# A change to a kernel

A Trainium2 kernel in raw Bass for eight cores. Each change is traced through the code before it is run; then its result is given, and at the end why.

## The inputs

From the reference program:

~~~python
D_MODEL = 2048
BATCH = 1
SEQ = 8192
DEPTH = 1
DEC_BATCH = 4
DEC_SEQ = 2048
HEAD_DIM = 128
N_HEADS_A = 8
N_KV_A = 2
N_HEADS_B = 8
D_A = N_HEADS_A * HEAD_DIM
D_KV_A = N_KV_A * HEAD_DIM
D_B = N_HEADS_B * HEAD_DIM
D_MIX = D_A + D_B
D_IN = D_A + 2 * D_KV_A + D_A + 4 * D_B
N_META = 16
GRID_W = 64
WIN_R_MAX = 8
WIN_C = 16
Q_BLOCK = 128
ROPE_THETA = 10000.0
EPS = 1e-6
def setup_inputs(seed: int = 0) -> dict:
    key = jax.random.key(seed)
    ks = jax.random.split(key, 12)
    f32 = jnp.float32
    return {
        "x_prompt": jax.random.normal(ks[0], (BATCH, SEQ, D_MODEL), f32),
        "x_sample": jax.random.normal(ks[1], (DEC_BATCH, DEC_SEQ, D_MODEL), f32),
        "meta_tokens": jax.random.normal(ks[2], (N_META, D_MODEL), f32),
        "norm_w": 1.0 + 0.02 * jax.random.normal(ks[3], (DEPTH, D_MODEL), f32),
        "w_in": jax.random.normal(ks[4], (DEPTH, D_MODEL, D_IN), f32) * D_MODEL ** -0.5,
        "q_norm_a": 1.0 + 0.02 * jax.random.normal(ks[5], (DEPTH, HEAD_DIM), f32),
        "k_norm_a": 1.0 + 0.02 * jax.random.normal(ks[6], (DEPTH, HEAD_DIM), f32),
        "q_norm_b": 1.0 + 0.02 * jax.random.normal(ks[7], (DEPTH, HEAD_DIM), f32),
        "k_norm_b": 1.0 + 0.02 * jax.random.normal(ks[8], (DEPTH, HEAD_DIM), f32),
        "rpb": 0.1 * jax.random.normal(ks[9], (DEPTH, N_HEADS_B, 2 * WIN_R_MAX - 1, 2 * WIN_C - 1), f32),
        "w_out": jax.random.normal(ks[10], (DEPTH, D_MIX, D_MODEL), f32) * D_MIX ** -0.5,
    }
~~~

## The kernel

This version passes the check below. Parts that the changes do not touch are left out, as marked.

~~~python
import contextlib
import numpy as np
import concourse.bass as bass
import concourse.mybir as mybir
from concourse.bass_utils import run_bass_kernel_spmd
F32 = mybir.dt.float32
BF16 = mybir.dt.bfloat16
ACT = mybir.ActivationFunctionType
ALU = mybir.AluOpType
AX = mybir.AxisListType
D = 2048
HD = 128
NEG = -30000.0
EPS = 1e-6
NCORES = 8
META = 12
G_QA, G_ZA, G_QB, G_KB, G_VB, G_ZB, G_OUT = 0, 6, 10, 14, 18, 22, 26
C_KV = 1024
SEQS = (
    {"tag": "p", "slots": 12, "own": 2, "nk": 64, "cls": (0, 1, 2, 2, 2, 2, 3, 4), "ncls": 5,
     "kts": [list(range(b, b + 5)) for b in range(8)]},
    {"tag": "s", "slots": 10, "own": 0, "nk": 16, "cls": (0, 1, 2, 2, 2, 2, 2, 2), "ncls": 3,
# ... lines 23 to 25 left out
    def __init__(self):
        self.steps, self.cnt, self.n = [], {}, {}
    def num(self, name):
        self.n[name] = self.n.get(name, 0) + 1
        return self.n[name] - 1
    def get(self, name):
        return self.cnt.get(name, 0)
    def add(self, kind, it, **incs):
        s = dict(it)
        s["kind"], s["at"] = kind, dict(self.cnt)
        for name, by in incs.items():
            self.cnt[name] = self.cnt.get(name, 0) + by
        self.steps.append(s)
def pipe(items, stages):
    n = len(items)
    for t in range(n + max(d for d, _ in stages)):
        for d, fn in stages:
            if 0 <= t - d < n:
                fn(items[t - d])
        yield
def vpos(seq, c):
    return (c + 51) % 64 if c < seq["nk"] else 64
def make_plan():
    P = Plan()
    groups = []
    for _ in SEQS:
        for hp in range(4):
# ... lines 53 to 56 left out
    def cast(g):
        P.add("cast", {"g": g}, dcast=16)
        cast_at[g] = P.get("dcast")
    hold = [True]
    def issue():
        if len(loaded) < len(groups):
            i = len(loaded) % (4 if len(loaded) < 4 else 2)
            g = groups[len(loaded)]
            P.add("wl", {"g": g, "slot": i, "cast": cast_at.get(g)}, **{f"dw{i}": 16})
            loaded.append((i, P.get(f"dw{i}")))
    used = [0]
    def next_w(g):
        while not hold[0] and len(loaded) < used[0] + 2 and len(loaded) < len(groups):
            issue()
        assert groups[used[0]] == g
        used[0] += 1
        return loaded[used[0] - 1]
# ... lines 74 to 76 left out
    def load(it):
        if it.get("src"):
            it["x"] = P.num("x")
            P.add("load", {**it, "bias_free": free["pr"][0]}, **{f"dxf{it['x'] % 2}": 16})
    def sq(it):
        if it.get("src"):
            P.add("sq", {**it, "pv_free": r_free[0]["pv"] if "vt" in it else P.get("pv")}, xst=3)
    def sc(it):
        if it.get("src"):
            P.add("sc", it, xb=1)
    def tr(it):
        if it.get("src"):
            it["pair"] = P.num("pair") % 2
            P.add("tr", it, xtr=1)
            it["xtr"] = P.get("xtr")
    def trev_a(it):
        if it.get("src"):
            P.add("trev", {**it, "chunks": (0, 8)})
            it["chunks"] = (8, 16)
    def trev(it):
        if it.get("src"):
            P.add("trev", {**it, "pfree": it.get("pfree", P.get("proj"))}, **{f"pr{it['pair']}": 1})
            xT[it["slot"]] = (f"pr{it['pair']}", P.get(f"pr{it['pair']}"))
    def pj(it):
        if it.get("first"):
            it["grp"]["w"] = next_w(it["grp"]["g"])
        it["pu"] = P.num("u") % 2
        P.add("pj", {**it, "w": it["grp"]["w"], "xT": xT.get(it.get("slot"))}, proj=1)
        it["proj"] = P.get("proj")
    def ev(it):
        pu = it["pu"]
        if it["what"] == "qk":
            it["k"] = P.num("k")
        if it["what"] == "z":
            P.add("zev", it, **{f"ev{pu}": 1})
        else:
            P.add("ev", it, **{f"ev{pu}": 1})
        it["ev"] = (f"ev{pu}", P.get(f"ev{pu}"))
    def rope(it):
        if it.get("rope"):
            it["r"] = P.num("rope") % 4
            it["bex_free"] = r_free[0]["bex"]
            P.add("rope", it, **{f"drope{it['r']}": 16})
            it["rope_at"] = P.get(f"drope{it['r']}")
    def kst(it):
        if it["what"] == "qk":
            P.add("kst", it, qst=4, qp={0: 1, 1: 4}.get(it["g"], 0))
            it["qst"], it["qp"] = P.get("qst"), P.get("qp")
    def qtok(it):
        if it["what"] == "qk":
            P.add("qtok", it, qr=1 if it["g"] == 0 else 0, qt=1)
    def qtr(it):
        if it["what"] == "qk":
            P.add("qtr", it, ttr=1)
            it["ttr"] = P.get("ttr")
    def qcp(it):
        if it["what"] == "qk":
            P.add("qcp", it, tcp=1)
    def kv(it):
        it["pu"] = P.num("u") % 2
        it["k"] = P.num("k")
        it["r_free"] = dict(r_free[0] if it["t"] < 13 else P.cnt)
        for name in ("sc", "pv", "xtr", "asc"):
            it["r_free"][name] = it["r_free"].get(name, 0)
        P.add("kv", {**it, "xT": xT[it["slot"]]}, proj=1)
        it["proj"] = P.get("proj")
    def vev(it):
        P.add("vev", it, vev=1)
        it["vev"] = P.get("vev")
    def kev(it):
        P.add("kev", it, **{f"ev{it['pu']}": 1})
        it["ev"] = (f"ev{it['pu']}", P.get(f"ev{it['pu']}"))
    marks = {"out": 0, "aproj": 0}
    r_free = [{}]
    free = {"sc": [0, 0], "pv": [0, 0], "xtr": [0, 0], "pr": [(0, 0), (0, 0)]}
    def bproj(seq, hp, by_tile=False):
        P.add("ones_b", {"hp": hp, "pv_at": P.get("pv")})
        own, n = seq["own"], seq["slots"]
        items = []
        for name, g, slots in (("KBT", G_KB, list(range(n)) + [META]), ("VBE", G_VB, list(range(n)) + [META]),
                               ("QTB", G_QB, range(own, own + 8)), ("ZGB", G_ZB, range(own, own + 8))):
            grp = {"g": g + hp}
            for i, slot in enumerate(slots):
                items.append({"dst": name, "slot": slot, "grp": grp, "first": i == 0, "hp": hp, "j": i if name[0] in "QZ" else slot,
                              "what": {"K": "qk", "Q": "qk", "V": "v", "Z": "z"}[name[0]], "g": {"K": 3, "Q": 2}.get(name[0], 0) if name[0] in "KQ" else None,
                              "sc_free": free["sc"][hp % 2], "pv_free": free["pv"][hp % 2], "xtr_free": free["xtr"][hp % 2]})
        if by_tile:
            n = seq["slots"] + 1
            items = [it for pair in zip(items[:n], items[n:2 * n]) for it in pair] + items[2 * n:]
            yield from pipe(items, [(6, qtr), (0, pj), (4, qtok), (1, ev), (1, kst), (6, qcp)])
            return
        yield from pipe(items, [(3, qtr), (0, pj), (1, ev), (1, kst), (2, qtok), (3, qcp)])
    def bias(seq, hp):
        P.add("bias", {"hp": hp, "tag": seq["tag"], "ncls": seq["ncls"], "pr": free["pr"][hp % 2], "out": marks["out"]}, **{f"dbias{hp % 2}": 16})
    def battn(seq, hp, gen, inside, after):
        items = [{"b": b, "hl": hl, "hp": hp, "cls": seq["cls"][b], "kts": [META] + seq["kts"][b], "q": b} for b in range(8) for hl in range(2)]
        ready = {"dbias": P.get(f"dbias{hp % 2}"), "tcp": P.get("tcp"), "z": (P.get("ev0"), P.get("ev1"))}
        pv0 = P.get("pv")
        for n, it in enumerate(items):
            it.update(ready)
            it["pv_free"] = pv0 + max(0, n - 2)
        def bs(it):
            it["pair"] = P.num("pair") % 2
            it["i"] = P.num("b")
            P.add("bs", it, sc=1)
            it["sc"] = P.get("sc")
        def badd(it):
            P.add("badd", it, **{f"pr{it['pair']}": 1})
            it["add"] = (f"pr{it['pair']}", P.get(f"pr{it['pair']}"))
        def bexp(it):
            P.add("bexp", it, bex=1)
            it["bex"] = P.get("bex")
        def bpv(it):
            P.add("bpv", it, pv=1)
            it["pv"] = P.get("pv")
        def bfin(it):
            P.add("bfin", it, rl=1, og=1)
        done = 0
        for n, _ in enumerate(pipe(items, [(0, bs), (0, badd), (0, bexp), (1, bpv), (1, bfin)])):
            want = min(inside, (n + 1) * inside // 16)
            for _ in range(want - done):
                next(gen, None)
            done = want
        for _ in range(after):
            next(gen, None)
        free["sc"][hp % 2], free["pv"][hp % 2] = P.get("sc"), P.get("pv")
        free["pr"][hp % 2] = (P.get("pr0"), P.get("pr1"))
        o = {"src": "ZGB", "hp": hp, "pair": P.num("pair") % 2, "pfree": marks["out"]}
        P.add("tr", {**o, "og": P.get("og")}, xtr=1)
        o["xtr"] = P.get("xtr")
        P.add("trev", o, **{f"pr{o['pair']}": 1})
        free["xtr"][hp % 2] = P.get("xtr")
    def kvphase(seq):
        nk = seq["nk"]
        items = []
        for t in range(nk + 1):
            it = {"t": t, "np": 128 if t < nk else 16, "what": "qk", "g": 1, "dst": "KAT", "tag": seq["tag"], "rope": (seq["tag"], t), "vt": vpos(seq, t)}
            if t == nk and seq["tag"] == "p":
                it.update(src=("p", META), slot=10 + t % 2, plain=True)
            elif t == nk:
                it["slot"] = META
            elif seq["tag"] == "p":
                it.update(src=("xall", t), slot=10 + t % 2, plain=True)
            elif t < 10:
                it["slot"] = t
            else:
                it.update(src=("rest", t - 10), slot=8 + t % 2)
            items.append(it)
        yield from pipe(items, [(0, load), (3, tr), (5, vev), (3, trev), (5, kev), (2, rope), (5, kst), (2, sc), (1, sq), (6, qtok),
                                (7, qtr), (7, qcp), (4, kv)])
    def aproj(seq):
        P.add("qrope", {"tag": seq["tag"]}, gq=1)
        items = []
        for what, g in (("qk", G_QA), ("z", G_ZA)):
            for hp in range(4):
                grp = {"g": g + hp}
                for j in range(8):
                    items.append({"dst": "QTA" if what == "qk" else "ZGA", "slot": seq["own"] + j, "j": j, "grp": grp, "first": j == 0, "hp": hp,
                                  "what": what, "g": 0, "tag": seq["tag"], "rope": False})
        yield from pipe(items, [(4, qtr), (0, pj), (1, ev), (3, qtok), (1, kst), (4, qcp)])
    def aattn(seq):
        nk = seq["nk"]
        begin = {"begin": {name: P.get(name) for name in ("tcp", "og", "ev0", "pr0", "pr1")}}
        units = []
        for h in range(8):
            for qc in range(2):
                for u in range(nk // 3 + 1):
                    units.append({"h": h, "qc": qc, "u": u, "cs": list(range(3 * u, min(3 * u + 3, nk + 1))), "nk": nk, "end": u == nk // 3, **begin})
        def score(it):
            it["i"] = P.num("a")
            it["tri"] = P.num("tri") % 2
            P.add("as", it, asc=1)
            it["asc"] = P.get("asc")
            P.add("aexp", it, **{f"tx{it['tri']}": 1})
            it["exp"] = (f"tx{it['tri']}", P.get(f"tx{it['tri']}"))
        def apv(it):
            P.add("apv", it, pv=1)
            if it["end"]:
                P.add("aoev", {**it, "pv": P.get("pv"), "e": P.num("oe") % 2}, oev=1, rl=1, og=1)
        todo = [g for g in groups[26:34] + groups[34:50] + groups[50:58] if g not in cast_at] if seq["tag"] == "p" else []
        for n, _ in enumerate(pipe(units, [(0, score), (2, apv)])):
            if todo and n % 11 == 1:
                cast(todo.pop(0))
        for h2 in range(4):
            o = {"src": "OGA", "h2": h2, "pair": P.num("pair") % 2}
            P.add("tr", {**o, "og": P.get("og")}, xtr=1)
            o["xtr"] = P.get("xtr")
            P.add("trev", {**o, "pv_at": P.get("pv")}, **{f"pr{o['pair']}": 1})
    def outproj(seq):
        ot = (P.get("pr0"), P.get("pr1"))
        items = []
        for n in range(8):
            grp = {"g": G_OUT + n}
            for j in range(8):
                items.append({"what": "out", "grp": grp, "first": j == 0, "j": j, "n": n, "tag": seq["tag"], "own": seq["own"], "ot": ot})
        def xres(it):
            it["y"] = P.num("y") % 4
            P.add("xres", it, **{f"dxr{it['y']}": 16})
            it["xres"] = P.get(f"dxr{it['y']}")
        def yst(it):
            P.add("yst", it, **{f"dout{it['y']}": 16})
        yield from pipe(items, [(4, ev), (4, yst), (0, xres), (3, pj)])
    def norms(seq, ticks=1):
        slots = list(range(seq["slots"])) + ([META] if seq["tag"] == "p" else [])
        items = [{"src": (seq["tag"], s), "slot": s, "pfree": marks["aproj"]} for s in slots]
        if ticks == 1:
            yield from pipe(items, [(0, load), (3, tr), (3, trev), (2, sc), (1, sq)])
        else:
            spread = [it if n == 0 else {} for it in items for n in range(ticks)]
            yield from pipe(spread, [(8, tr), (8, trev_a), (9, trev), (6, sc), (4, sq), (0, load)])
    for seq in SEQS:
        p = seq["tag"] == "p"
        gen = bproj(seq, 0, p)
        if p:
            for i, _ in enumerate(norms(seq)):
                if i == 6:
                    P.add("rpb", {}, dcr=16)
                if i == 8:
                    issue()
                    issue()
                    hold[0] = False
                if i >= 4:
                    next(gen)
                    next(gen)
        bias(seq, 0)
        for _ in gen:
            pass
        if p:
            P.add("wkv", {}, dwk=16)
            P.add("shift", {}, sh=4)
        n = seq["slots"] + 1
        for hp in range(3):
            bias(seq, hp + 1)
            gen = bproj(seq, hp + 1)
            battn(seq, hp, gen, 2 * n + 8, 2)
            for _ in gen:
                pass
            if p and hp == 1:
                P.add("wsc", {}, wsc=1)
        P.add("qrld", {"tag": seq["tag"], "row_free": P.get("proj")}, dqr=16)
        r_free[0] = dict(P.cnt)
        gen = kvphase(seq)
        battn(seq, 3, gen, 17, 0)
        for _ in gen:
            pass
        for _ in aproj(seq):
            pass
        marks["aproj"] = P.get("proj")
        aattn(seq)
        if seq["tag"] == "p":
            P.add("wkv", {}, dwk=16)
            gen = norms(SEQS[1], 4)
        else:
            gen = iter(())
        for _ in outproj(seq):
            next(gen, None)
        for _ in gen:
            pass
        marks["out"] = P.get("proj")
    return P
def build_program():
    P = make_plan()
    nc = bass.Bass("TRN2", target_bir_lowering=False)
    es = contextlib.ExitStack()
    def dram(name, shape, kind="ExternalInput", dt=F32):
        return nc.dram_tensor(name, list(shape), dt, kind=kind).ap()
# ... lines 343 to 350 left out
    wbf = nc.dram_tensor("wbf", [G_OUT + 8, 128, 16 * 256], BF16).ap()
# ... lines 352 to 356 left out
    with es:
        base = (nc.sbuf_base + 63) // 64 * 64
        cursor = [base]
        def place(name, shape, dt, offset=None):
            size = int(np.prod(shape[1:])) * (4 if dt == F32 else 2)
            if offset is None:
                offset = cursor[0]
                cursor[0] += (size + 31) // 32 * 32
            return nc.alloc_sbuf_tensor_at(name, list(shape), dt, offset=offset)
        def area(size):
            cursor[0] += (size + 31) // 32 * 32
            return cursor[0] - (size + 31) // 32 * 32
        identb = place("identb", [128, 128], BF16)
# ... lines 370 to 378 left out
        qt = [place(f"qt{i}", [128, 256], BF16) for i in range(2)]
# ... lines 380 to 382 left out
        QR = {"p": place("QRp", [128, 8, 2, 128], F32, o_xt), "s": place("QRs", [128, 8, 2, 128], F32, o_xt + 10 * 4096)}
        OTB = place("OTB", [128, 8, 1024], BF16)
        o_og = area(16384)
        OGA = place("OGA", [128, 8, 1024], BF16, o_og)
# ... lines 387 to 391 left out
        QTA = place("QTA", [128, 8, 1024], BF16, o_x)
        PT = [place(f"PT{i}", [128, 1536], BF16, o_x + 16384 + 3072 * i) for i in range(3)]
        PTB = [place(f"PTB{i}", [128, 768], BF16, o_x + 16384 + 1536 * i) for i in range(3)]
        o_r = area(66656)
        KAT = place("KAT", [128, 2, 8208], BF16, o_r)
        VAE = place("VAE", [128, 65, 2, 130], BF16, o_r + 32832)
        KBT = [place(f"KBT{i}", [128, 2, 13 * 128], BF16, o_r + 21760 * i) for i in range(2)]
        VBE = [place(f"VBE{i}", [128, 13, 2, 130], BF16, o_r + 21760 * i + 6656) for i in range(2)]
        QTB = [place(f"QTB{i}", [128, 2, 1024], BF16, o_r + 21760 * i + 13440) for i in range(2)]
        ZGB = [place(f"ZGB{i}", [128, 8, 256], BF16, o_r + 21760 * i + 17536) for i in range(2)]
        BIAS = [place("BIAS0", [128, 5, 2, 768], BF16, o_x), place("BIAS1", [128, 5, 2, 768], BF16, o_r + 43520)]
        OTA = place("OTA", [128, 8, 1024], BF16, o_r + 43520)
# ... lines 404 to 411 left out
        SB = [place(f"SB{i}", [128, 768], F32, o_g + 3072 * i) for i in range(2)]
        SB3 = [place(f"SB3_{i}", [128, 768], F32, o_r + 3584 + 3072 * i) for i in range(2)]
        PTB3 = [place(f"PTB3_{i}", [128, 768], BF16, o_r + 9728 + 1536 * i) for i in range(3)]
        OE = [place(f"OE{i}", [128, 2, 2, 129], F32, o_g + 2112 * i) for i in range(2)]
# ... lines 416 to 418 left out
        psA = es.enter_context(nc.psum_tensor("psA", [128, 6, 512], F32))
        psB = es.enter_context(nc.psum_tensor("psB", [128, 2, 512], F32))
        names = ["dcast", "dcr", "sh", "wsc", "dqr", "gq", "dc", "dcp", "ini", "iniA", "dwk", "xst", "xb", "xtr", "pr0", "pr1", "tx0", "tx1", "proj", "ev0", "ev1", "vev", "qst", "qp", "qr",
                 "qt", "ttr", "tcp", "sc", "bex", "pv", "rl", "og", "asc", "oev"]
        names += [f"{n}{i}" for n in ("dxf", "dbias") for i in range(2)] + [f"{n}{i}" for n in ("drope", "dxr", "dout", "dw") for i in range(4)]
        sem = {n: es.enter_context(nc.semaphore(n)) for n in names}
        class Engine:
            def __init__(self, e):
                self.e, self.passed = e, {}
            def wait_ge(self, name, value):
                if value > self.passed.get(name, 0):
                    self.passed[name] = value
                    self.e.wait_ge(sem[name], value)
        def proj_bank(pu):
            return psA[:, 5, :] if pu == 0 else psB[:, 0, :]
        def pair_bf(p):
            return psA[:, 2 * p:2 * p + 2, :].bitcast(BF16).rearrange("p a n -> p (a n)")
        def pair_f(p):
            return psA[:, 2 * p:2 * p + 2, :].rearrange("p a n -> p (a n)")
        psT = psB[:, 1, :].bitcast(BF16)
        psOB = psA[:, 4, 0:129]
        def pso(j):
            return psB[:, j // 2, (j % 2) * 256:(j % 2) * 256 + 129]
        def heads(t):
            return t.rearrange("p (h d) -> p h d", h=2)
        def rows(s):
            name, t = s["src"]
            src = {"xall": xall, "rest": xrest, "p": xloc["p"], "s": xloc["s"]}[name]
            return src[t * 128:(t + 1) * 128, :]
        def qk_dst(s):
            if s["dst"] == "KAT":
                return KAT[:, :, s["t"] * 128:s["t"] * 128 + s["np"]]
            j = s["j"]
            if s["dst"] == "QTA":
                return QTA[:, 2 * s["hp"]:2 * s["hp"] + 2, j * 128:(j + 1) * 128]
            return (KBT if s["dst"] == "KBT" else QTB)[s["hp"] % 2][:, :, j * 128:(j + 1) * 128]
        def sync_program():
# ... lines 456 to 458 left out
            for s in P.steps:
# ... lines 460 to 470 left out
                elif kind == "qrld":
                    sp.wait_ge("proj", s["row_free"])
                    SP.dma_start(out=QR[s["tag"]][:], in_=ropes[s["tag"] + "q"][0:8, :, :, :].rearrange("j p a d -> p j a d")).then_inc(sem["dqr"], 16)
                elif kind == "rope":
# ... lines 475 to 480 left out
                elif kind == "xres":
                    y, j, n = s["y"], s["j"], s["n"]
                    sp.wait_ge("qt", at("qt"))
                    sp.wait_ge("og", at("og"))
                    sp.wait_ge("ev0", at("ev0"))
                    sp.wait_ge("ev1", at("ev1"))
# ... lines 487 to 490 left out
        def pool_program():
            po, POOL = Engine(nc.gpsimd), nc.gpsimd
            POOL.dma_start(out=identb[:], in_=identd[:, :]).then_inc(sem["dcp"], 16)
            for s in P.steps:
                at = lambda n: s["at"].get(n, 0)
                kind = s["kind"]
                if kind == "wl":
                    po.wait_ge("proj", at("proj"))
                    src = w_grp
                    if s["cast"]:
                        po.wait_ge("dcast", s["cast"])
                        src = wbf
                    POOL.dma_start(out=ws[s["slot"]][:].rearrange("p c n -> p (c n)"), in_=src[s["g"], :, :]).then_inc(sem[f"dw{s['slot']}"], 16)
                elif kind == "cast":
                    po.wait_ge("asc", at("asc"))
# ... lines 506 to 510 left out
                elif kind == "bias":
# ... lines 512 to 514 left out
                    po.wait_ge("xb", at("xb"))
                    po.wait_ge("proj", s["out"])
                    po.wait_ge("sh", 4 if hp == 1 else 0)
                    dst = BIAS[hp % 2][:].rearrange("p c h n -> p (c h n)")[:, 0:s["ncls"] * 1536]
                    POOL.dma_start(out=dst, in_=biases[s["tag"]][hp, :, :, :].rearrange("p c n -> p (c n)")).then_inc(sem[f"dbias{hp % 2}"], 16)
                elif kind == "kst" and s["g"] == 0:
                    k, b = s["k"] % 3, s["k"] % 2
# ... lines 522 to 524 left out
                    sv = rq[:, s["j"], 1, :].rearrange("p (a s d) -> p a s d", a=2, s=2)
                    po.wait_ge(*s["ev"])
                    po.wait_ge("qt", s["k"] - 1)
                    po.wait_ge("gq", at("gq"))
                    for h2 in range(2):
                        POOL.tensor_tensor(out=ov[:, :, :, h2, :], in0=xv[:, :, :, 1 - h2, :],
# ... lines 531 to 533 left out
                elif kind == "kst" and s["g"] == 1:
                    k, b, q0 = s["k"] % 3, s["k"] % 2, at("qp")
                    rt = rope_t[s["r"]]
                    po.wait_ge(*s["ev"])
                    po.wait_ge("qt", s["k"] - 1)
                    po.wait_ge("bex", s["bex_free"])
                    POOL.tensor_tensor(out=heads(wxg[b][:]), in0=heads(wk[k][:]), in1=gt[:, s["g"], :].unsqueeze(1).broadcast_to([128, 2, 128]),
# ... lines 541 to 546 left out
                    for h2 in range(2):
                        ins = POOL.tensor_tensor(out=ov[:, :, :, h2, :], in0=xv[:, :, :, 1 - h2, :],
                                                 in1=sv[:, :, h2, :].unsqueeze(1).broadcast_to([128, 2, 2, 32]), op=ALU.mult)
                    ins.then_inc(sem["qp"], 1)
                    POOL.tensor_tensor(out=heads(wt1[b][:]), in0=heads(wxg[b][:]), in1=rt[:, 0, :].unsqueeze(1).broadcast_to([128, 2, 128]),
                                       op=ALU.mult).then_inc(sem["qp"], 1)
                    po.wait_ge("qp", q0 + 3)
                    POOL.tensor_tensor(out=wt1[b][:], in0=wt1[b][:], in1=wt2[b][:], op=ALU.add).then_inc(sem["qp"], 1)
        def act_program():
            ac, ACTE = Engine(nc.scalar), nc.scalar
            ac.wait_ge("ini", 5)
            ACTE.activation(out=negc[:], in_=negc[:], func=ACT.Ln, scale=128.0).then_inc(sem["iniA"], 1)
            ac.wait_ge("iniA", 1)
            ACTE.activation(out=negc[:], in_=negc[:], func=ACT.Exp, scale=0.5).then_inc(sem["iniA"], 1)
            for s in P.steps:
                at = lambda n: s["at"].get(n, 0)
                kind = s["kind"]
                if kind == "sq":
                    x, i = s["x"], s["x"] % 2
                    ac.wait_ge(f"dxf{i}", 16 * (x // 2 + 1))
                    ac.wait_ge("xtr", at("xtr"))
                    ac.wait_ge("pv", s["pv_free"])
                    ACTE.activation(out=xb[i][:], in_=xf[i][:], func=ACT.Square, accum_out=st[i][:, 0:1]).then_inc(sem["xst"], 1)
                    ac.wait_ge("xst", 3 * x + 1)
                    ACTE.activation(out=st[i][:, 1:2], in_=st[i][:, 0:1], func=ACT.Ln, scale=1.0 / D, bias=epst[:]).then_inc(sem["xst"], 1)
                    ac.wait_ge("xst", 3 * x + 2)
                    ACTE.activation(out=st[i][:, 2:3], in_=st[i][:, 1:2], func=ACT.Exp, scale=-0.5).then_inc(sem["xst"], 1)
                elif kind == "kev":
                    k = s["k"]
                    ac.wait_ge("vev", s["vev"])
                    ac.wait_ge("qt", k - 2)
                    ACTE.copy(out=wk[k % 3][:], in_=proj_bank(s["pu"])[:, 0:256]).then_inc(sem[f"ev{s['pu']}"], 1)
                elif kind == "kst":
                    k, q0 = s["k"] % 3, at("qst")
                    w = wst[s["k"] % 4]
                    ac.wait_ge(*s["ev"])
                    ac.wait_ge("qt", s["k"] - 3)
                    for h in range(2):
                        hs = slice(h * 128, (h + 1) * 128)
                        ACTE.activation(out=junk[:, hs], in_=wk[k][:, hs], func=ACT.Square, accum_out=w[:, h:h + 1]).then_inc(sem["qst"], 1)
                    ac.wait_ge("qst", q0 + 2)
                    ACTE.activation(out=w[:, 2:4], in_=w[:, 0:2], func=ACT.Ln, scale=1.0 / HD, bias=epst[:]).then_inc(sem["qst"], 1)
                    ac.wait_ge("qst", q0 + 3)
                    ACTE.activation(out=w[:, 4:6], in_=w[:, 2:4], func=ACT.Exp, scale=-0.5).then_inc(sem["qst"], 1)
                elif kind == "zev":
                    ac.wait_ge("proj", s["proj"])
                    if s["dst"] == "ZGB":
                        ac.wait_ge("xtr", s["xtr_free"])
                        dst = ZGB[s["hp"] % 2][:, s["j"], :]
                    else:
                        ac.wait_ge("xtr", at("xtr"))
                        dst = OGA[:, s["j"], s["hp"] * 256:(s["hp"] + 1) * 256]
                    ACTE.activation(out=dst, in_=proj_bank(s["pu"])[:, 0:256], func=ACT.Silu).then_inc(sem[f"ev{s['pu']}"], 1)
                elif kind == "bexp":
                    n = 128 * len(s["kts"])
                    ac.wait_ge(*s["add"])
                    ac.wait_ge("sh", 4)
                    ac.wait_ge("pv", s["pv_free"])
                    ac.wait_ge("xtr", at("xtr"))
                    ACTE.activation(out=(PTB3 if s["hp"] == 3 else PTB)[s["i"] % 3][:, 0:n], in_=(SB3 if s["hp"] == 3 else SB)[s["i"] % 2][:, 0:n], func=ACT.Exp, bias=negc[:, 1:2]).then_inc(sem["bex"], 1)
                elif kind == "aexp":
                    p = s["i"] % 3
                    ac.wait_ge("asc", s["asc"])
                    ac.wait_ge("pv", at("pv"))
                    ac.wait_ge("xtr", at("xtr"))
                    tri, n = s["tri"], len(s["cs"]) - s["end"]
                    ins = ACTE.activation(out=PT[p][:, 0:512 * n].rearrange("p (a n) -> p a n", a=n), in_=psA[:, 3 * tri:3 * tri + n, :], func=ACT.Exp,
                                          bias=negc[:, 0:1])
                    if s["end"]:
                        ins = ACTE.activation(out=PT[p][:16, 512 * n:512 * n + 512], in_=psA[:16, 3 * tri + n, :], func=ACT.Exp, bias=negc[:16, 0:1])
                    ins.then_inc(sem[f"tx{tri}"], 1)
                elif kind == "yst":
                    y, j, n = s["y"], s["j"], s["n"]
                    ac.wait_ge(*s["ev"])
                    dst = yout[0 if s["tag"] == "p" else 1, j * 128:(j + 1) * 128, n * 256:(n + 1) * 256]
                    ACTE.dma_start(out=dst, in_=ysb[y][:]).then_inc(sem[f"dout{y}"], 16)
        def dve_program():
            dv, DVE = Engine(nc.vector), nc.vector
# ... lines 625 to 634 left out
            sc = float(HD) ** -0.5
            DVE.tensor_scalar(out=gt[:, 0, :], in0=gt[:, 0, :], scalar1=sc, scalar2=None, op0=ALU.mult).then_inc(ini, 1)
            DVE.tensor_scalar(out=gt[:, 2, :], in0=gt[:, 2, :], scalar1=sc, scalar2=None, op0=ALU.mult).then_inc(ini, 1)
            dv.wait_ge("ini", N_INI)
            for s in P.steps:
                at = lambda n: s["at"].get(n, 0)
                kind = s["kind"]
                if kind == "sc":
                    i = s["x"] % 2
                    dv.wait_ge("xst", 3 * s["x"] + 3)
                    DVE.tensor_scalar(out=xb[i][:], in0=xf[i][:], scalar1=st[i][:, 2:3], scalar2=None, op0=ALU.mult).then_inc(sem["xb"], 1)
                elif kind == "shift":
                    sh = sem["sh"]
                    dv.wait_ge("dcr", 16)
                    DVE.tensor_reduce(out=gmx[:, 4:5], in_=rpbt[:], axis=AX.X, op=ALU.max).then_inc(sh, 1)
                    dv.wait_ge("sh", 1)
                    DVE.tensor_scalar(out=gmx[:, 5:6], in0=gmx[:, 4:5], scalar1=0.0, scalar2=None, op0=ALU.max).then_inc(sh, 1)
                    dv.wait_ge("iniA", 2)
                    dv.wait_ge("sh", 2)
                    DVE.tensor_tensor(out=negc[:, 1:2], in0=negc[:, 1:2], in1=gmx[:, 5:6], op=ALU.add).then_inc(sh, 1)
                    dv.wait_ge("sh", 3)
                    DVE.tensor_scalar(out=negc[:], in0=negc[:], scalar1=-1.0, scalar2=None, op0=ALU.mult).then_inc(sh, 1)
                elif kind == "wsc":
                    dv.wait_ge("dwk", at("dwk"))
                    for c in range(16):
                        ins = DVE.tensor_scalar(out=wkv[:, c, :], in0=wkv[:, c, :], scalar1=normw[:, c:c + 1], scalar2=None, op0=ALU.mult)
                    ins.then_inc(sem["wsc"], 1)
                elif kind == "qrope":
                    gq = sem["gq"]
# ... lines 664 to 668 left out
                    for h2 in range(2):
                        ins = DVE.tensor_tensor(out=sv[:, :, :, h2, :], in0=sv[:, :, :, h2, :],
                                                in1=gv[:, :, 1 - h2, :].unsqueeze(1).broadcast_to([128, 8, 2, 32]), op=ALU.mult)
                    ins.then_inc(gq, 1)
                elif kind == "trev":
                    dv.wait_ge("xtr", s["xtr"])
                    pr = sem[f"pr{s['pair']}"]
                    if s["src"] == "ZGB":
                        dv.wait_ge("proj", s["pfree"])
                        DVE.tensor_copy(out=OTB[:, 2 * s["hp"]:2 * s["hp"] + 2, :].rearrange("p h t -> p (h t)"), in_=pair_bf(s["pair"])).then_inc(pr, 1)
                    elif s["src"] == "OGA":
                        dv.wait_ge("pv", s["pv_at"])
                        DVE.tensor_copy(out=OTA[:, 2 * s["h2"]:2 * s["h2"] + 2, :].rearrange("p h t -> p (h t)"), in_=pair_bf(s["pair"])).then_inc(pr, 1)
                    elif s.get("plain"):
                        dv.wait_ge("proj", s["pfree"])
                        DVE.tensor_copy(out=xnT[:, s["slot"], :, :].rearrange("p c t -> p (c t)"), in_=pair_bf(s["pair"])).then_inc(pr, 1)
                    else:
                        c0, c1 = s.get("chunks", (0, 16))
                        dv.wait_ge("proj", s.get("pfree", 0))
                        ins = DVE.tensor_tensor(out=xnT[:, s["slot"], c0:c1, :], in0=pair_bf(s["pair"]).rearrange("p (c t) -> p c t", c=16)[:, c0:c1, :],
                                                in1=normw[:, c0:c1].unsqueeze(2).broadcast_to([128, c1 - c0, 128]), op=ALU.mult)
                        if c1 == 16:
                            ins.then_inc(pr, 1)
                elif kind == "ones_b":
                    if s["hp"] < 2:
                        dv.wait_ge("pv", s["pv_at"])
                        DVE.memset(VBE[s["hp"]][:, :, :, 128:129], 1.0)
                elif kind == "ev":
                    src = proj_bank(s["pu"])[:, 0:256]
                    done = sem[f"ev{s['pu']}"]
                    dv.wait_ge("proj", s["proj"])
                    if s["what"] == "qk":
                        dv.wait_ge("qt", s["k"] - 2)
                        DVE.tensor_copy(out=wk[s["k"] % 3][:], in_=src).then_inc(done, 1)
                    elif s["what"] == "v":
                        dv.wait_ge("pv", s["pv_free"])
                        DVE.tensor_copy(out=VBE[s["hp"] % 2][:, s["slot"], :, 0:128], in_=heads(src)).then_inc(done, 1)
                    else:
                        y = s["y"]
                        dv.wait_ge(f"dxr{y}", s["xres"])
                        dv.wait_ge(f"dout{y}", at(f"dout{y}"))
                        DVE.tensor_tensor(out=ysb[y][:], in0=src, in1=xres[y][:], op=ALU.add).then_inc(done, 1)
                elif kind == "vev":
                    m = s["np"]
                    dv.wait_ge("proj", s["proj"])
                    dv.wait_ge("pv", s["r_free"]["pv"])
                    dv.wait_ge("xtr", s["r_free"]["xtr"])
                    DVE.memset(VAE[:m, s["vt"], :, 128:129], 1.0)
                    DVE.tensor_copy(out=VAE[:m, s["vt"], :, 0:128], in_=heads(proj_bank(s["pu"])[:m, 256:512])).then_inc(sem["vev"], 1)
                elif kind == "qtok":
                    k = s["k"]
# ... lines 720 to 723 left out
                    if s["g"] > 1:
                        for h in range(2):
                            hs = slice(h * 128, (h + 1) * 128)
                            ins = DVE.scalar_tensor_tensor(out=q[:, hs], in0=wk[k % 3][:, hs], scalar=w[:, 4 + h:5 + h], in1=gt[:, s["g"], :],
                                                           op0=ALU.mult, op1=ALU.mult)
                        ins.then_inc(sem["qt"], 1)
                        continue
                    dv.wait_ge("qp", s["qp"])
                    if s["g"] == 0:
                        DVE.tensor_tensor(out=wt1[b][:], in0=wt1[b][:], in1=wt2[b][:], op=ALU.add).then_inc(sem["qr"], 1)
                        dv.wait_ge("qr", at("qr") + 1)
                    DVE.tensor_tensor(out=heads(q[:]), in0=heads(wt1[b][:]), in1=rs, op=ALU.mult).then_inc(sem["qt"], 1)
                elif kind == "qcp":
                    dv.wait_ge("ttr", s["ttr"])
                    if s["dst"] in ("KBT", "QTB"):
                        dv.wait_ge("sc", s["sc_free"])
                        dv.wait_ge("pv", s["pv_free"])
                    elif s["dst"] == "KAT":
                        dv.wait_ge("sc", s["r_free"]["sc"])
                        dv.wait_ge("pv", s["r_free"]["pv"])
                        dv.wait_ge("xtr", s["r_free"]["xtr"])
                    else:
                        dv.wait_ge("xtr", at("xtr"))
                    m = s.get("np", 128)
                    DVE.tensor_copy(out=qk_dst(s), in_=heads(psT[:, 0:256])[:, :, 0:m]).then_inc(sem["tcp"], 1)
                elif kind == "badd":
                    n, i = 128 * len(s["kts"]), s["i"]
                    dv.wait_ge("sc", s["sc"])
                    dv.wait_ge(f"dbias{s['hp'] % 2}", s["dbias"])
                    dv.wait_ge("bex", i - 1)
                    for y in range(4):
                        dv.wait_ge(f"dout{y}", at(f"dout{y}"))
                    DVE.tensor_tensor(out=(SB3 if s["hp"] == 3 else SB)[i % 2][:, 0:n], in0=pair_f(s["pair"])[:, 0:n], in1=BIAS[s["hp"] % 2][:, s["cls"], s["hl"], 0:n],
                                      op=ALU.add).then_inc(sem[f"pr{s['pair']}"], 1)
                elif kind == "bfin":
                    z = ZGB[s["hp"] % 2][:, s["b"], s["hl"] * 128:(s["hl"] + 1) * 128]
                    dv.wait_ge("pv", s["pv"])
                    dv.wait_ge("ev0", s["z"][0])
                    dv.wait_ge("ev1", s["z"][1])
                    dv.wait_ge("og", at("og"))
                    DVE.reciprocal(out=rl[:, 0:1], in_=psOB[:, 128:129]).then_inc(sem["rl"], 1)
                    dv.wait_ge("rl", at("rl") + 1)
                    DVE.scalar_tensor_tensor(out=z, in0=psOB[:, 0:128], scalar=rl[:, 0:1], in1=z, op0=ALU.mult, op1=ALU.mult).then_inc(sem["og"], 1)
                elif kind == "aoev":
                    o = OE[s["e"]]
                    dv.wait_ge("pv", s["pv"])
                    dv.wait_ge("qp", at("qp"))
                    dv.wait_ge("ev0", at("ev0"))
                    dv.wait_ge("ev1", at("ev1"))
                    DVE.tensor_copy(out=o[:], in_=psB[:].rearrange("p a (b c) -> p a b c", b=2)[:, :, :, 0:129]).then_inc(sem["oev"], 1)
                    dv.wait_ge("oev", at("oev") + 1)
                    dv.wait_ge("og", at("og"))
                    DVE.reciprocal(out=rl[:].rearrange("p (a b c) -> p a b c", a=2, b=2), in_=o[:, :, :, 128:129]).then_inc(sem["rl"], 1)
                    dv.wait_ge("rl", at("rl") + 1)
                    for j in range(4):
                        z = OGA[:, s["qc"] * 4 + j, s["h"] * 128:(s["h"] + 1) * 128]
                        ins = DVE.scalar_tensor_tensor(out=z, in0=o[:, j // 2, j % 2, 0:128], scalar=rl[:, j:j + 1], in1=z, op0=ALU.mult, op1=ALU.mult)
                    ins.then_inc(sem["og"], 1)
        def pe_program():
            pe, PE = Engine(nc.tensor), nc.tensor
            pe.wait_ge("dcp", 16)
            for s in P.steps:
                at = lambda n: s["at"].get(n, 0)
                kind = s["kind"]
                if kind == "tr":
# ... lines 789 to 792 left out
                    if s["src"] in ("ZGB", "OGA"):
                        pe.wait_ge("og", s["og"])
                    else:
                        pe.wait_ge("xb", s["x"] + 1)
                    for c in range(16):
# ... lines 798 to 804 left out
                        ins = PE.transpose(out=pair_bf(p)[:, c * 128:(c + 1) * 128], in_=blk, identity=identb[:])
                    ins.then_inc(sem["xtr"], 1)
                elif kind in ("pj", "kv"):
                    pu = s["pu"]
                    pe.wait_ge(f"ev{pu}", at(f"ev{pu}"))
                    pe.wait_ge("tx1" if pu == 0 else "oev", at("tx1") if pu == 0 else at("oev"))
                    if kind == "kv":
                        pe.wait_ge("dwk", at("dwk"))
# ... lines 813 to 815 left out
                    else:
                        slot, ready = s["w"]
                        pe.wait_ge(f"dw{slot}", ready)
                        w, n = ws[slot], 256
                        if s["what"] == "out":
                            pe.wait_ge("pr0", s["ot"][0])
                            pe.wait_ge("pr1", s["ot"][1])
                        else:
                            pe.wait_ge(*s["xT"])
                    for c in range(16):
                        if s["what"] == "out":
                            lhs = (OTA if c < 8 else OTB)[:, c % 8, s["j"] * 128:(s["j"] + 1) * 128]
                        else:
                            lhs = xnT[:, s["slot"], c, :]
                        ins = PE.matmul(proj_bank(pu)[:, 0:n], lhsT=lhs, rhs=w[:, c, :], start=(c == 0), stop=(c == 15))
                    ins.then_inc(sem["proj"], 1)
                elif kind == "qtr":
                    pe.wait_ge("qt", s["k"] + 1)
                    pe.wait_ge("tcp", at("tcp"))
                    pe.wait_ge("oev", at("oev"))
                    for h in range(2):
                        ins = PE.transpose(out=psT[:, h * 128:(h + 1) * 128], in_=qt[s["k"] % 2][:, h * 128:(h + 1) * 128], identity=identb[:])
                    ins.then_inc(sem["ttr"], 1)
                elif kind == "bs":
                    p, hl, b, i = s["pair"], s["hl"], s["b"], s["hp"] % 2
                    pe.wait_ge(f"pr{p}", at(f"pr{p}"))
                    pe.wait_ge("tx0", at("tx0"))
                    pe.wait_ge("tx1", at("tx1"))
                    pe.wait_ge("tcp", s["tcp"])
                    for n, kt in enumerate(s["kts"]):
                        ins = PE.matmul(pair_f(p)[:, n * 128:(n + 1) * 128], lhsT=KBT[i][:, hl, kt * 128:(kt + 1) * 128],
                                        rhs=QTB[i][:, hl, b * 128:(b + 1) * 128], start=True, stop=True)
                    ins.then_inc(sem["sc"], 1)
                elif kind == "bpv":
                    hl, i, pt = s["hl"], s["hp"] % 2, (PTB3 if s["hp"] == 3 else PTB)[s["i"] % 3]
                    pe.wait_ge("bex", s["bex"])
                    pe.wait_ge("og", at("og"))
                    pe.wait_ge("tx1", at("tx1"))
                    pe.wait_ge("ev0", s["z"][0])
                    pe.wait_ge("ev1", s["z"][1])
                    last = len(s["kts"]) - 1
                    for n, kt in enumerate(s["kts"]):
                        ins = PE.matmul(psOB, lhsT=pt[:, n * 128:(n + 1) * 128], rhs=VBE[i][:, kt, hl, 0:129], start=(n == 0), stop=(n == last))
                    ins.then_inc(sem["pv"], 1)
                elif kind == "as":
                    p, g, begin = s["tri"], s["h"] // 4, s["begin"]
                    pe.wait_ge(f"tx{p}", at(f"tx{p}"))
                    pe.wait_ge("tcp", begin["tcp"])
                    pe.wait_ge("og", begin["og"])
                    pe.wait_ge("ev0", begin["ev0"])
                    pe.wait_ge("pr0", begin["pr0"])
                    pe.wait_ge("pr1", begin["pr1"])
                    for i, c in enumerate(s["cs"]):
                        m = 128 if c < s["nk"] else 16
                        ins = PE.matmul(psA[:m, 3 * p + i, :], lhsT=KAT[:, g, c * 128:c * 128 + m], rhs=QTA[:, s["h"], s["qc"] * 512:(s["qc"] + 1) * 512],
                                        start=True, stop=True)
                    ins.then_inc(sem["asc"], 1)
                elif kind == "apv":
                    g, pt = s["h"] // 4, PT[s["i"] % 3]
                    pe.wait_ge(*s["exp"])
                    if s["u"] == 0:
                        pe.wait_ge("oev", at("oev"))
                        pe.wait_ge("ev1", at("ev1"))
                        pe.wait_ge("tcp", at("tcp"))
                    for i, c in enumerate(s["cs"]):
                        m = 128 if c < s["nk"] else 16
                        for j in range(4):
                            ins = PE.matmul(pso(j), lhsT=pt[:m, i * 512 + j * 128:i * 512 + (j + 1) * 128], rhs=VAE[:m, vpos(s, c), g, 0:129],
                                            start=(s["u"] == 0 and i == 0 and j % 2 == 0), stop=s["end"], skip_group_check=True)
                    ins.then_inc(sem["pv"], 1)
        sync_program()
        pool_program()
# ... lines 888 to 891 left out
N_INI = 7
def _rope_tables(rows, cols):
    half = 64
    inv = (10000.0 ** (-np.arange(0, half, 2, dtype=np.float32) / half)).astype(np.float32)
    ar = rows.astype(np.float32)[:, None] * inv[None, :]
    ac = cols.astype(np.float32)[:, None] * inv[None, :]
    cr, sr, cc, sc = np.cos(ar), np.sin(ar), np.cos(ac), np.sin(ac)
    C = np.concatenate([cr, cr, cc, cc], axis=1)
    S = np.concatenate([-sr, sr, -sc, sc], axis=1)
    return np.stack([C, S], axis=1).astype(np.float32)
def _tile_rope(T):
    p = np.arange(128)
    return _rope_tables(2 * T + p // 64, p % 64)
def _meta_rope():
    r = np.zeros((128,), np.int64) - 1
    c = np.arange(128) % 16
    return _rope_tables(r, c)
def _tables(tag, rows, tiles, copied, rpb):
    seq = SEQS[0] if tag == "p" else SEQS[1]
# ... lines 911 to 913 left out
    for b in range(8):
        if seq["cls"].index(seq["cls"][b]) != b:
            continue
        T = tiles[seq["own"] + b]
# ... lines 918 to 929 left out
_NC_CACHE = {}
def kernel(x_prompt, x_sample, meta_tokens, norm_w, w_in, q_norm_a, k_norm_a, q_norm_b, k_norm_b, rpb, w_out):
# ... lines 932 to 943 left out
    def tile(xs, t):
        return xs[t * 128:(t + 1) * 128]
# ... lines 946 to 975 left out
    for i in range(NCORES):
# ... lines 977 to 979 left out
        for j in range(8):
            T = 15 - j if hi else j
# ... lines 982 to 984 left out
~~~

## The check

Each version is built for the chip and then run in the instruction-level simulator with its race detector on. The run must end, and the outputs must be finite and agree with the reference within bounds. A version can fail by a data race, a semaphore race, a deadlock, NaN or inf, wrong values, a read of memory that it has not written, or a refusal by the build. The simulator fills memory that was never written with NaN and refuses most reads of bytes that still belong to an earlier tile. The race detector takes semaphore waits and drains, with what follows from them, as order. Queue order serves between TensorE's matmuls and transposes, except in the row-tile case below; on another engine it does not order a compute instruction's write after an earlier compute instruction's read, whatever the distance. It also counts as data races, when nothing orders them, two engines on one PSUM bank and 32-partition quadrant, reads included; two matmuls from different row tiles of one tiling mode into one bank and quadrant; and two Pool instructions in which different Q7 cores both read or both write the same 16 partitions, the cores being counted from each operand's start partition. A wait on an engine's compute instruction covers its earlier compute instructions. Most reads of SBUF or PSUM bytes last written under another tensor's name are refused, padding included.

## Change 1, to the kernel above

~~~diff
--- before.py
+++ after.py
@@ -158,7 +158,7 @@
             grp = {"g": g + hp}
             for i, slot in enumerate(slots):
                 items.append({"dst": name, "slot": slot, "grp": grp, "first": i == 0, "hp": hp, "j": i if name[0] in "QZ" else slot,
-                              "what": {"K": "qk", "Q": "qk", "V": "v", "Z": "z"}[name[0]], "g": {"K": 3, "Q": 2}.get(name[0], 0) if name[0] in "KQ" else None,
+                              "on_act": by_tile and name == "VBE", "what": {"K": "qk", "Q": "qk", "V": "v", "Z": "z"}[name[0]], "g": {"K": 3, "Q": 2}.get(name[0], 0) if name[0] in "KQ" else None,
                               "sc_free": free["sc"][hp % 2], "pv_free": free["pv"][hp % 2], "xtr_free": free["xtr"][hp % 2]})
         if by_tile:
             n = seq["slots"] + 1
@@ -225,7 +225,6 @@
         yield from pipe(items, [(0, load), (3, tr), (5, vev), (3, trev), (5, kev), (2, rope), (5, kst), (2, sc), (1, sq), (6, qtok),
                                 (7, qtr), (7, qcp), (4, kv)])
     def aproj(seq):
-        P.add("qrope", {"tag": seq["tag"]}, gq=1)
         items = []
         for what, g in (("qk", G_QA), ("z", G_ZA)):
             for hp in range(4):
@@ -279,8 +278,9 @@
     def norms(seq, ticks=1):
         slots = list(range(seq["slots"])) + ([META] if seq["tag"] == "p" else [])
         items = [{"src": (seq["tag"], s), "slot": s, "pfree": marks["aproj"]} for s in slots]
-        if ticks == 1:
-            yield from pipe(items, [(0, load), (3, tr), (3, trev), (2, sc), (1, sq)])
+        if ticks == 2:
+            spread = [it if n == 0 else {} for it in items for n in range(ticks)]
+            yield from pipe(spread, [(6, tr), (6, trev), (5, sc), (3, sq), (0, load)])
         else:
             spread = [it if n == 0 else {} for it in items for n in range(ticks)]
             yield from pipe(spread, [(8, tr), (8, trev_a), (9, trev), (6, sc), (4, sq), (0, load)])
@@ -288,15 +288,14 @@
         p = seq["tag"] == "p"
         gen = bproj(seq, 0, p)
         if p:
-            for i, _ in enumerate(norms(seq)):
-                if i == 6:
+            for i, _ in enumerate(norms(seq, 2)):
+                if i == 12:
                     P.add("rpb", {}, dcr=16)
-                if i == 8:
+                if i == 16:
                     issue()
                     issue()
                     hold[0] = False
-                if i >= 4:
-                    next(gen)
+                if i >= 8:
                     next(gen)
         bias(seq, 0)
         for _ in gen:
@@ -317,9 +316,17 @@
         r_free[0] = dict(P.cnt)
         gen = kvphase(seq)
         battn(seq, 3, gen, 17, 0)
+        queries = aproj(seq)
+        ticks = seq["nk"] + 8
+        for i in range(17, ticks):
+            next(gen)
+            if i == 19:
+                P.add("qrope", {"tag": seq["tag"]}, gq=1)
+            if i >= ticks - 3:
+                next(queries)
         for _ in gen:
             pass
-        for _ in aproj(seq):
+        for _ in queries:
             pass
         marks["aproj"] = P.get("proj")
         aattn(seq)
@@ -435,7 +442,8 @@
             return psA[:, 2 * p:2 * p + 2, :].bitcast(BF16).rearrange("p a n -> p (a n)")
         def pair_f(p):
             return psA[:, 2 * p:2 * p + 2, :].rearrange("p a n -> p (a n)")
-        psT = psB[:, 1, :].bitcast(BF16)
+        def psT(s):
+            return (psA[:, 4, :] if s["dst"] == "QTA" and s["j"] % 2 == 0 else psB[:, 1, :]).bitcast(BF16)
         psOB = psA[:, 4, 0:129]
         def pso(j):
             return psB[:, j // 2, (j % 2) * 256:(j % 2) * 256 + 129]
@@ -571,6 +579,10 @@
                     ACTE.activation(out=st[i][:, 1:2], in_=st[i][:, 0:1], func=ACT.Ln, scale=1.0 / D, bias=epst[:]).then_inc(sem["xst"], 1)
                     ac.wait_ge("xst", 3 * x + 2)
                     ACTE.activation(out=st[i][:, 2:3], in_=st[i][:, 1:2], func=ACT.Exp, scale=-0.5).then_inc(sem["xst"], 1)
+                elif kind == "ev" and s.get("on_act"):
+                    ac.wait_ge("proj", s["proj"])
+                    ac.wait_ge("pv", s["pv_free"])
+                    ACTE.copy(out=VBE[s["hp"] % 2][:, s["slot"], :, 0:128], in_=heads(proj_bank(s["pu"])[:, 0:256])).then_inc(sem[f"ev{s['pu']}"], 1)
                 elif kind == "kev":
                     k = s["k"]
                     ac.wait_ge("vev", s["vev"])
@@ -693,7 +705,7 @@
                     if s["hp"] < 2:
                         dv.wait_ge("pv", s["pv_at"])
                         DVE.memset(VBE[s["hp"]][:, :, :, 128:129], 1.0)
-                elif kind == "ev":
+                elif kind == "ev" and not s.get("on_act"):
                     src = proj_bank(s["pu"])[:, 0:256]
                     done = sem[f"ev{s['pu']}"]
                     dv.wait_ge("proj", s["proj"])
@@ -745,7 +757,7 @@
                     else:
                         dv.wait_ge("xtr", at("xtr"))
                     m = s.get("np", 128)
-                    DVE.tensor_copy(out=qk_dst(s), in_=heads(psT[:, 0:256])[:, :, 0:m]).then_inc(sem["tcp"], 1)
+                    DVE.tensor_copy(out=qk_dst(s), in_=heads(psT(s)[:, 0:256])[:, :, 0:m]).then_inc(sem["tcp"], 1)
                 elif kind == "badd":
                     n, i = 128 * len(s["kts"]), s["i"]
                     dv.wait_ge("sc", s["sc"])
@@ -831,10 +843,11 @@
                     ins.then_inc(sem["proj"], 1)
                 elif kind == "qtr":
                     pe.wait_ge("qt", s["k"] + 1)
-                    pe.wait_ge("tcp", at("tcp"))
+                    pe.wait_ge("tcp", s["k"] - 1 if s["dst"] == "QTA" else s["k"])
+                    pe.wait_ge("og", at("og") if s["dst"] == "QTA" else 0)
                     pe.wait_ge("oev", at("oev"))
                     for h in range(2):
-                        ins = PE.transpose(out=psT[:, h * 128:(h + 1) * 128], in_=qt[s["k"] % 2][:, h * 128:(h + 1) * 128], identity=identb[:])
+                        ins = PE.transpose(out=psT(s)[:, h * 128:(h + 1) * 128], in_=qt[s["k"] % 2][:, h * 128:(h + 1) * 128], identity=identb[:])
                     ins.then_inc(sem["ttr"], 1)
                 elif kind == "bs":
                     p, hl, b, i = s["pair"], s["hl"], s["b"], s["hp"] % 2
~~~

### Trace

1. The diff, hunk by hunk.
- bproj: items gain `on_act`, true for VBE when `by_tile` (prompt, hp 0).
- aproj: `qrope` leaves its head.
- norms: the one-tick form becomes two ticks, with tr and trev at 6, sc 5, sq 3, load 0.
- Main loop: thresholds 12, 16 and 8, one `next(gen)` per tick.
- After battn 3: the kv pipe is stepped by hand, `qrope` is added at i == 19, and three aproj ticks are mixed in.
- psT becomes a function: bank psA 4 for QTA with even j, otherwise psB 1.
- ACT gains an `ev` branch that writes VBE and increments ev0/ev1. DVE skips those items.
- qcp reads psT(s).
- qtr waits for tcp at k-1 (QTA) or k, and for og.

2. Do ev0/ev1 now have two writers? DVE and ACT both increment them, and so did zev and kev before. by_tile order is K0, V0, K1, V1, ..., and `pu` alternates from 0, so K uses ev0 and V uses ev1 through 26 items. Then Q and Z alternate through both. Before a pj on pu, PE waits `ev{pu}` at the count, so one bank's increments are serial: the next increment needs a matmul that follows the previous one. Each value therefore has one meaning, whichever engine gives it.

3. The ACT `ev` operands: copy from PSUM fp32 to SBUF bf16, `[128,2,128]`, which is legal. Is the bank shared? V sits in psB 0 while K sits in psA 5, different banks. Column 128 of VBE is written by the DVE memset of ones_b; ACT writes 0:128, disjoint bytes. Readers: bpv waits ev0 and ev1 at `ready`, taken after the generator is exhausted, so all V writes are covered. The memset is seen by PE through ev0, whose last DVE increments follow it on DVE. Are those DVE increments within z[0]? K items increment ev0 from DVE after the memset, and a wait on an engine's compute instruction covers its earlier compute instructions. Closed.

4. Could ACT order cause a deadlock? The step list is one total order and every wait refers to earlier steps, provided each engine issues in that order. ACT `ev` waits proj of an earlier step. In by_tile the stages run qtr at 6, pj at 0, qtok at 4, ev at 1, kst at 1. No wait points forward.

5. norms(seq, 2): a spread item is present on even ticks only. Per item n: load 2n, sq 2n+3, sc 2n+5, tr/trev 2n+6. The list order in a tick is tr, trev, sc, sq, load. `sq` at tick 2n+3 writes xb[x%2] and waits `xtr` at the count. Item n-2 transposes at 2n+2, earlier, so xtr = n-1 covers tr of n-2. Good. The load of item n at 2n into xf[n%2] must follow sc of n-2 at 2n+1. That is one tick later than the load! Does the load wait on the number at that point? Its wait is in sync_program, left out. In the ticks==4 form, load is at 4n and sc of n-2 at 4n-8+6 = 4n-2, earlier; in the one-tick form, sc of n-2 is at n, where load comes first in list order, before sc. So the load of item n preceded sc of n-2 in the passing form as well, and a count-based `at("xb")` would have failed there; the kvphase pipe has the same arrangement (load 0 first, sc 2 later). The wait must therefore be by index, on x, and the issue order of the left-out lines does not change with this. SP load waits for xb of item n-2 and later SP steps queue behind it; sc of n-2 depends only on sq and on load n-2. No cycle follows.

6. Correction on step 5's parity: sc of n-2 falls at 2(n-2)+5 = 2n+1, as stated, and no step between requires load n. Stands.

7. st[i] and xst: sq increments by 3 and waits 3x+1. sq of n at 2n+3 overwrites st[n%2] and xb. The reader sc of n-2 precedes the tr of n-2 by xb, which xtr covers. `free["pr"]` is (0,0) here and `bias_free` is unchanged. pair alternates by tr; tr waits are in left-out lines 789 to 792, and trev increments pr right after tr, as before.

8. Does bproj find xT[slot]? Main loop: at tick i=8, one `next(gen)`. pipe tick 0 of gen does pj of K0 and slot 0's trev came at tick 6. Tick i gives item i-8, slot (i-8)//2; slot s's trev is at 2s+6, pj K at 2s+8. The enumerated body runs after the tick's yield. Last item is META, index 12: trev at 30, pj at 32. The spread has 26 entries and pipe runs n+6 = 32 ticks, i to 31, then the rest of gen drains. SEQS order makes slots 12 plus META, 13 items; `xT` exists for every one. pj waits `xT`, so this holds at run time too.

9. Weights: `hold[0]` clears at i == 16, but pj of K0 comes at i == 8. next_w then asserts `groups[used[0]] == g` and returns `loaded[used[0]-1]`. With hold true nothing is issued there, so loaded must be filled by left-out lines 74 to 76. In the old code the first next(gen) came at i=4, hold ended at i=8: first K at tick 4, first V also (item 1). Now K0 at i=8 and V0 at i=9, both before 16, as before. Q's first item, index 26, comes at tick 34, after the hold. Groups 2 and 3 are issued at 16. Old Q start was tick 17 of the old clock, again after 8. Same order of issue against use.

10. wl slots: first four in slots 0 to 3, then alternate by len%2. The wl wait is `proj` at the count. With `len(loaded) < used+2` group 4 (slot 0) is loaded at next_w of group 2 or later; slot 0 holds group 0 (K), whose last pj is item 24, before Q at 26. At next_w for Q: used = 2, loaded = 4, so no issue. At Z: used = 3, issue group 4 in slot 0; proj then counts all K. Closed.

11. kv ticks. battn runs 16+1 = 17 ticks: pipe of 16 items with maximum delay 1 gives 17. want at n=15 is 17, so next is called 17 times (0 to 16). ticks = nk+8: pipe length is nk+1+7 = nk+8 ticks, numbers 0 to nk+7. The loop i from 17 to nk+7 makes each remaining one, so `next(gen)` never raises StopIteration. nk=16: i 17 to 23, and i==19 occurs. nk=64: 17 to 71.

12. qrope at i=19: DVE waits are in left-out lines 664 to 668; it writes sv (QR) with gv, presumably after dqr. QR for p lies at o_xt, over the area of xnT slots 0 to 7 (each 4096 bytes; 8192 bytes is two slots, 0 and 1), and for s at o_xt+10*4096, slots 10 and 11. Is the xnT there still needed? qrld already writes them at the `proj` taken before kvphase, so prompt kv uses slots 10 and 11 and never 0 or 1; its own slots start at 2. For s, META slot 12, rest in 8 and 9, own 0..7. So data is unaffected by qrope moving earlier. Pool waits gq at the count for g==0 kst, which follows i=19 always: queries' first kst occurs at tick 1, at i=ticks-2. gq = 1, or 2 for s. Is gt needed unscaled by others? qrope only reads gt.

13. Queries' three ticks. i=nk+5: after gen tick nk+5, queries tick 0: pj of Q0. Tick nk+6: pj1, ev0, kst0. Tick nk+7: pj2, ev1, kst1. Stage order in aproj is qtr, pj, ev, qtok, kst, qcp, with qtok at 3, so those come after gen ends. Gen's last kv item t=nk: kv at nk+4, vev/kev/kst at nk+5, qtok nk+6, qtr and qcp nk+7. `u` is numbered in pj/kv order: kv(nk) u0, Q0 follows; banks alternate. `k` for kv items is numbered in kv at nk+4; for Q in ev at nk+6, after. So k order: K_nk = m, Q0 = m+1, Q1 = m+2. qtok order: K_{nk} at nk+6, K_{nk-1} at nk+5; Q0 at query tick 3. qt increments are in k order.

14. Pool kst: `q0 = at("qp")` and waits `qp` q0+3; qp increments four for g 1, one for g 0. Pool order is step order: K_nk kst at nk+5, Q0's at nk+6. Q0: `qt` >= k-1, i.e. k-2 done by qtok: K_{nk-1} at nk+5. Q1: qt >= m+1, requiring K_nk at nk+6. Both earlier. The qtok wait `qp` s["qp"] follows. ACT kst waits `qt` k-3 and qst q0+2, serial. wk[k%3] write by ev waits qt >= k-2, fine for g 0; the readers of wk[k%3] of k-3 include Pool and ACT, which qtok k-3 follows through qp and qst (lines 720 to 723 left out). wst[k%4] likewise.

15. rope buffers r are numbered only for kv items with `rope`; queries have rope False. QTA lies at o_x, xf/xb area presumably; qcp QTA waits `xtr` at the count. BIAS0 is also at o_x: hp 2's bias, read by badd of battn 2 on DVE; battn 3 uses BIAS1 in the R area. PT starts at o_x+16384. QTA's qcp on DVE writes after badd's read on DVE: same engine, but a later `sc`/`bex` chain; qcp for queries comes after gen, and does ttr lead back to it? ttr follows qt, which increments on DVE after those reads, and PE waited on it; order is closed through PE. Loads xf: the last load is META, t=nk, consumed by sc then tr, covered by xtr at the count. For s, the last load is t=15, also covered, since META has no src.

16. The pj in the kv tail: pj waits `ev{pu}` at the count. Q0 at nk+5 after kv(nk) on the other bank; Q0 shares the bank with kv(nk-1), whose K half is evacuated by kev and V half by vev at nk+4. kev waits vev, so ev covers both. Q1's bank is kv(nk)'s: kev at nk+5, covered by at in nk+6. Good. Its tx1/oev waits remain. Slot check: queries' slots own+j: p 2,3,4 (norm data intact); s 0,1,2, xnT not overwritten by rest in 8, 9. Next_w for G_QA at tick 0: groups order unchanged, wl waits proj at the count.

17. psT banks. QTA even j uses psA 4, shared with psOB (bpv/bfin), with pair_f? pairs are psA 0-3, so not bank 4. Tri 1 is psA 3-5, so bank 4 serves attention scores. aproj qtr waits og at the count: all bfin reads done. tx1 readers: earlier aexp of the previous sequence read bank 4. For s, PE has waited `tx1` in earlier pj on pu 0, `Engine.passed` recording it. Afterwards `as` writes bank 4 after `tcp` begin. Closed.

18. qtr's new tcp waits are absolute numbers: `s["k"] - 1`, and `k`. k counts every qk item; tcp counts each qcp, also qk only. qcp order equals k order? In pipes, K items are processed in order; between kv and query streams, K_nk's qcp at nk+7, Q0's later. So tcp = k means items 0..k-1 copied. Non-QTA: previous item copied, psB 1 free. QTA k: items to k-2 copied; its bank was used by j-2. At j=0: bank psA 4, k-1 is K_nk in psB 1. At j=1: psB 1, last used by K_nk = k-2, covered. At the hp boundary, j=7 then j=0, alternation goes on. After QTA the next qtr is KBT of s, waiting tcp k, all done; and `as` intervenes.

19. Two engines in one bank: PE transposes QTA j+1 to one bank while DVE copies j from the other. aproj stage order has qtr(4) and qcp(4) in the same tick, as before. Is `qt[k%2]` reused safely? qtok k writes q after qtr k-2; that wait is in lines 720 to 723, probably ttr. In by_tile qtok at 4, qtr at 6 with pairs: K index 2s, qtok at 2s+4, qtr at 2s+6. This part is unchanged.

20. psB 1 against psB 0 use: proj bank pu 1 is psB 0, distinct. Bank 5 is proj pu 0, distinct from bank 4. Could bpv of battn 3 collide in bank 4? The og wait covers all 128 bfin. zev OGA: writes OGA, waits xtr; unaffected since z items start at index 32.

21. kst steps of Q on Pool write wt1/wt2[b], b = k%2; qtok of k-2 read them, and Pool waits qt >= k-1, which is k-2 done. For g 0, `qr`: DVE add waits at("qr")+1, sequential. wxg is unaffected. QR read by Pool waits gq; does the DVE qtok use rs? It is reached through earlier lines. aoev's `qp` wait covers the Pool reads of the o_g buffers.

22. `t < 13` r_free in kvphase: r_free is dict(P.cnt) for t >= 13, unaffected by the queries' new places. KAT/VAE regions lie apart from o_x.

23. Weighing. Nothing found breaks an order. The riskiest new access is the QTA transpose into psA bank 4, closed by the `og` wait before battn 3's ZGB transpose, which `pe.wait_ge("og", at("og") if s["dst"] == "QTA" else 0)` repeats, and by the k-1 tcp wait. What remains is in left-out lines: the load's wait and qrope's wait for dqr. The forecast is a pass.

Verdict before the run: it passes the check (chance of passing: 77 in 100).

### Result

The version passed the check. It also gave the right result on a Trainium2 chip.

## Why change 1 passed

A near version failed with a data race:

~~~text
PsumBankConflict: PSUM bank conflict (core 0): PE WRITE(psB) and the earlier DVE READ(psB) both use PSUM bank 7, partitions 0-31, and nothing orders them: the earlier instruction is DVE instruction #30 and engine PE is only synchronized with DVE instructions through #29.
Prior Instruction I-7682 : DVE TensorCopy out=[dt.bfloat16@KBT0_82_set:[[3328, 128], [1664, 2], [1, 128]]] in=[dt.bfloat16@psB_set+1024:[[2048, 128], [1, 256]]]  update:S[tcp]++1
[cut]
~~~

From that version to this one (the hunks that bear on the fault; 7 others are left out):

~~~diff
--- before.py
+++ after.py
@@ -436,6 +443,6 @@
         def pair_f(p):
             return psA[:, 2 * p:2 * p + 2, :].rearrange("p a n -> p (a n)")
-        def psT(k):
-            return psB[:, 1, :].bitcast(BF16)[:, (k % 2) * 256:(k % 2) * 256 + 256]
+        def psT(s):
+            return (psA[:, 4, :] if s["dst"] == "QTA" and s["j"] % 2 == 0 else psB[:, 1, :]).bitcast(BF16)
         psOB = psA[:, 4, 0:129]
         def pso(j):
@@ -747,5 +758,5 @@
                         dv.wait_ge("xtr", at("xtr"))
                     m = s.get("np", 128)
-                    DVE.tensor_copy(out=qk_dst(s), in_=heads(psT(s["k"]))[:, :, 0:m]).then_inc(sem["tcp"], 1)
+                    DVE.tensor_copy(out=qk_dst(s), in_=heads(psT(s)[:, 0:256])[:, :, 0:m]).then_inc(sem["tcp"], 1)
                 elif kind == "badd":
                     n, i = 128 * len(s["kts"]), s["i"]
@@ -833,8 +844,9 @@
                 elif kind == "qtr":
                     pe.wait_ge("qt", s["k"] + 1)
-                    pe.wait_ge("tcp", s["k"] - 1)
+                    pe.wait_ge("tcp", s["k"] - 1 if s["dst"] == "QTA" else s["k"])
+                    pe.wait_ge("og", at("og") if s["dst"] == "QTA" else 0)
                     pe.wait_ge("oev", at("oev"))
                     for h in range(2):
-                        ins = PE.transpose(out=psT(s["k"])[:, h * 128:(h + 1) * 128], in_=qt[s["k"] % 2][:, h * 128:(h + 1) * 128], identity=identb[:])
+                        ins = PE.transpose(out=psT(s)[:, h * 128:(h + 1) * 128], in_=qt[s["k"] % 2][:, h * 128:(h + 1) * 128], identity=identb[:])
                     ins.then_inc(sem["ttr"], 1)
                 elif kind == "bs":
~~~

The riskiest place is the transpose staging bank. `psT(s)` is `psB[:, 1, :]` for every non-QTA item, and alternates between psA 4 and psB 1 for QTA. The deciding rule, in the message and in the Trainium skill's PSUM page, is that two engines may not use one bank and quadrant unordered, even at disjoint columns.

`pe.wait_ge("tcp", s["k"] - 1 if s["dst"] == "QTA" else s["k"])` keeps it. For KBT, QTB and KAT, copies 0 to k-1 are done before transpose k. For QTA, copies to k-2 suffice, since that item last used the same bank, except for the first QTA item of a sequence, whose psA 4 was last used by `psOB`. The `bfin` reads of `psOB` are over by then: before the hp 3 ZGB transpose PE already waits `og` at the same count, so `pe.wait_ge("og", at("og") if s["dst"] == "QTA" else 0)` adds no wait.

The near version only split psB 1 into column halves by `k % 2` and waited `s["k"] - 1` for all. Its message shows a DVE copy from psB_set+1024 to the start of KBT0 that nothing orders before the PE write. That fits item 0, whose half is the first. The PE write must then be transpose 1, which waits `tcp` at 0, that is, not at all; transpose 2 waits `tcp` at 1, so it and the later ones follow copy 0. The other half is still bank 7. Here transpose 1 waits `tcp` at 1.

The trace in hindsight. Step 18 decided it, with step 17 for psA 4. False: step 12, "over the area of xnT slots 0 to 7"; QRp is 8 × 2 × 128 × 4 = 8192 bytes, slots 0 and 1, as the step then says itself. False: step 20, "covers all 128 bfin"; at the prompt's queries 64 exist, and only at the sample's 128. Neither matters to the verdict. Steps 5 (the load's wait), 12 (qrope's waits), 14, 19 and 21 (lines before qtok) and 15 ("presumably") rested on left-out lines or guesses. Step 9's weight issue rests on unseen lines too. False: step 4, "every wait refers to earlier steps"; by step 5's own ticks the load of item n, at 2n, has to wait for the `sc` of item n-2, which stands later in the list, at 2n+1. Step 5 argues that no cycle follows, so the verdict is not touched. The pass settles these doubts for the simulator; the chip run gave right values.

To carry over. When a PSUM staging buffer is doubled and its wait relaxed by one, check that the two buffers lie in different banks or different 32-partition quadrants for every kind of item, and that the second buffer's earlier readers are waited for; two column halves of one bank on the same partitions still collide.
